# Expert token indices computed for all experts in one pass from the top-2 choices, with the routing-weight chain regrouped and the gather waits recounted

A Trainium2 kernel in raw Bass, reviewed for correctness before it was run.

## The reference

~~~python
import jax, jax.numpy as jnp
from jax import lax
import numpy as np
D_MODEL = 1024
BATCH = 1
SEQ = 256
DEPTH = 2
DEC_BATCH = 8
DEC_SEQ = 4
PAST_LEN = 2048
PAGE_SIZE = 128
N_A_LAYERS = (DEPTH + 1) // 2
N_B_LAYERS = DEPTH // 2
N_VRES = max(N_B_LAYERS - 1, 0)
CHUNK = 128
A_WIDTH = 2 * D_MODEL
A_GROUPS = 8
A_GROUP_DIM = A_WIDTH // A_GROUPS
HEAD_DIM = 64
N_HEADS = D_MODEL // HEAD_DIM
LORA_W = 64
LORA_A = 64
LORA_V = 32
LORA_G = 160
D_FF = 2816
N_EXPERTS = 8
TOP_K = 2
RMS_EPS = 1e-6
LN_EPS = 1e-5
GN_EPS = 64e-5
kernel_name = "gmlp_chunk_rwkv7_hybrid_step"
def _rmsnorm(x, g):
    xf = x.astype(jnp.float32)
    y = xf * lax.rsqrt(jnp.mean(xf * xf, axis=-1, keepdims=True) + RMS_EPS)
    return (y * g.astype(jnp.float32)).astype(x.dtype)
def _layernorm(x, g, b):
    xf = x.astype(jnp.float32)
    xc = xf - jnp.mean(xf, axis=-1, keepdims=True)
    y = xc * lax.rsqrt(jnp.mean(xc * xc, axis=-1, keepdims=True) + LN_EPS)
    return (y * g.astype(jnp.float32) + b.astype(jnp.float32)).astype(x.dtype)
def _chunk_sgu_mix(h, w_in, b_in, ln_g, ln_b, w_s, b_s, w_out):
    bsz, t, _ = h.shape
    L = min(t, CHUNK)
    n_chunks = t // L
    z = jax.nn.gelu(h @ w_in + b_in, approximate=False)
    u, v = jnp.split(z, 2, axis=-1)
    v = _layernorm(v, ln_g, ln_b)
    mask = jnp.tril(jnp.ones((L, L), dtype=bool))
    w_c = jnp.where(mask, w_s[:, :L, :L], 0).astype(v.dtype)
    vc = v.reshape(bsz, n_chunks, L, A_GROUPS, A_GROUP_DIM)
    mixed = jnp.einsum("gts,bcsgd->bctgd", w_c, vc) + b_s[:, :L].T[:, :, None].astype(v.dtype)
    out = u * mixed.reshape(bsz, t, A_WIDTH)
    return out @ w_out, v
def _wkv7_scan(r, decay, k, v, kk, alpha, s0):
    def step(s, inp):
        r_t, w_t, k_t, v_t, kk_t, a_t = inp
        s_kk = jnp.einsum("bhij,bhj->bhi", s, kk_t)
        s = (s * w_t[:, :, None, :]
             - s_kk[..., None] * (kk_t * a_t)[:, :, None, :]
             + v_t[..., None] * k_t[:, :, None, :])
        y = jnp.einsum("bhij,bhj->bhi", s, r_t)
        return s, y
    xs = tuple(jnp.swapaxes(z, 0, 1) for z in (r, decay, k, v, kk, alpha))
    s_last, ys = lax.scan(step, s0, xs)
    return jnp.swapaxes(ys, 0, 1), s_last
def _rwkv7_mix(h, shift0, wkv0, v_first, vres, mu, w_rkv, w0, w1, w2, a0, a1, a2,
               g1, g2, k_k, k_a, r_k, lnx_g, lnx_b, w_out):
    bsz, t, _ = h.shape
    h_prev = jnp.concatenate([shift0[:, None, :].astype(h.dtype), h[:, :-1]], axis=1)
    xx = h_prev - h
    mixed = h[None] + xx[None] * mu[:, None, None, :]
    r, k, v = jnp.einsum("sbtd,sde->sbte", mixed[:3], w_rkv)
    xv, xw, xa, xg = mixed[2], mixed[3], mixed[4], mixed[5]
    w_log = -jax.nn.softplus(-(w0 + jnp.tanh(xw @ w1) @ w2)) - 0.5
    decay = jnp.exp(-jnp.exp(w_log.astype(jnp.float32)))
    if vres is None:
        v_first = v
    else:
        v0, v1, v2 = vres
        v = v + (v_first - v) * jax.nn.sigmoid(v0 + (xv @ v1) @ v2)
    alpha = jax.nn.sigmoid(a0 + (xa @ a1) @ a2)
    g = jax.nn.sigmoid(xg @ g1) @ g2
    def heads(z):
        return z.reshape(bsz, t, N_HEADS, HEAD_DIM).astype(jnp.float32)
    kk = heads(k * k_k)
    kk = kk / jnp.maximum(jnp.sqrt(jnp.sum(kk * kk, axis=-1, keepdims=True)), 1e-12)
    k = k * (1 + (alpha - 1) * k_a)
    rh, kh, vh, ah, wh = heads(r), heads(k), heads(v), heads(alpha), heads(decay)
    y, s_last = _wkv7_scan(rh, wh, kh, vh, kk, ah, wkv0.astype(jnp.float32))
    yc = y - jnp.mean(y, axis=-1, keepdims=True)
    y = yc * lax.rsqrt(jnp.mean(yc * yc, axis=-1, keepdims=True) + GN_EPS)
    y = y.reshape(bsz, t, D_MODEL) * lnx_g.astype(jnp.float32) + lnx_b.astype(jnp.float32)
    bonus = jnp.sum(rh * kh * r_k.astype(jnp.float32), axis=-1, keepdims=True) * vh
    y = (y + bonus.reshape(bsz, t, D_MODEL)).astype(h.dtype)
    out = (y * g) @ w_out
    return out, h[:, -1].astype(shift0.dtype), s_last.astype(wkv0.dtype), v_first
def _swiglu(h, wg, wu, wd):
    return (jax.nn.silu(h @ wg) * (h @ wu)) @ wd
def _moe(h, router, wg, wu, wd):
    shp = h.shape
    xt = h.reshape(-1, D_MODEL)
    logits = (xt @ router).astype(jnp.float32)
    top_v, top_i = lax.top_k(logits, TOP_K)
    top_w = jax.nn.softmax(top_v, axis=-1)
    gates = jnp.sum(jax.nn.one_hot(top_i, N_EXPERTS, dtype=jnp.float32) * top_w[..., None],
                    axis=1).astype(h.dtype)
    y = jnp.zeros_like(xt)
    for e in range(N_EXPERTS):
        y = y + gates[:, e:e + 1] * _swiglu(xt, wg[e], wu[e], wd[e])
    return y.reshape(shp)
def _trunk(x, shift_in, wkv_in, p):
    chunk_v, shift_out, wkv_out = [], [], []
    v_first = None
    for i in range(DEPTH):
        j = i // 2
        h = _rmsnorm(x, p["norm_mix_g"][i])
        if i % 2 == 0:
            y, v_rows = _chunk_sgu_mix(h, p["a_w_in"][j], p["a_b_in"][j], p["a_ln_g"][j],
                                       p["a_ln_b"][j], p["a_w_s"][j], p["a_b_s"][j],
                                       p["a_w_out"][j])
            chunk_v.append(v_rows)
        else:
            vres = None if j == 0 else (p["b_v0"][j - 1], p["b_v1"][j - 1], p["b_v2"][j - 1])
            y, s_row, s_wkv, v_first = _rwkv7_mix(
                h, shift_in[j], wkv_in[j], v_first, vres, p["b_mu"][j], p["b_w_rkv"][j],
                p["b_w0"][j], p["b_w1"][j], p["b_w2"][j], p["b_a0"][j], p["b_a1"][j],
                p["b_a2"][j], p["b_g1"][j], p["b_g2"][j], p["b_k_k"][j], p["b_k_a"][j],
                p["b_r_k"][j], p["b_lnx_g"][j], p["b_lnx_b"][j], p["b_w_out"][j])
            shift_out.append(s_row)
            wkv_out.append(s_wkv)
        x = x + y
        h = _rmsnorm(x, p["norm_ffn_g"][i])
        if i % 2 == 0:
            x = x + _swiglu(h, p["f_w_gate"][j], p["f_w_up"][j], p["f_w_down"][j])
        else:
            x = x + _moe(h, p["m_router"][j], p["m_w_gate"][j], p["m_w_up"][j], p["m_w_down"][j])
    return _rmsnorm(x, p["norm_out_g"]), chunk_v, shift_out, wkv_out
def setup_inputs(seed: int = 0) -> dict:
    key = jax.random.key(seed)
    ks = iter(jax.random.split(key, 64))
    D = D_MODEL
    def nrm(shape, scale):
        return jax.random.normal(next(ks), shape, jnp.float32) * scale
    def uni(shape, lo, hi):
        return jax.random.uniform(next(ks), shape, jnp.float32, lo, hi)
    return {
        "x_prompt": nrm((BATCH, SEQ, D), 1.0),
        "x_sample": nrm((DEC_BATCH, DEC_SEQ, D), 1.0),
        "state_shift": nrm((N_B_LAYERS, DEC_BATCH, D), 1.0),
        "state_wkv": nrm((N_B_LAYERS, DEC_BATCH, N_HEADS, HEAD_DIM, HEAD_DIM), 0.3),
        "norm_mix_g": 1.0 + nrm((DEPTH, D), 0.02),
        "norm_ffn_g": 1.0 + nrm((DEPTH, D), 0.02),
        "norm_out_g": 1.0 + nrm((D,), 0.02),
        "a_w_in": nrm((N_A_LAYERS, D, 2 * A_WIDTH), D ** -0.5),
        "a_b_in": nrm((N_A_LAYERS, 2 * A_WIDTH), 0.02),
        "a_ln_g": 1.0 + nrm((N_A_LAYERS, A_WIDTH), 0.02),
        "a_ln_b": nrm((N_A_LAYERS, A_WIDTH), 0.02),
        "a_w_s": nrm((N_A_LAYERS, A_GROUPS, CHUNK, CHUNK), 0.5 * CHUNK ** -0.5),
        "a_b_s": 1.0 + nrm((N_A_LAYERS, A_GROUPS, CHUNK), 0.1),
        "a_w_out": nrm((N_A_LAYERS, A_WIDTH, D), A_WIDTH ** -0.5),
        "b_mu": uni((N_B_LAYERS, 6, D), 0.0, 1.0),
        "b_w_rkv": nrm((N_B_LAYERS, 3, D, D), D ** -0.5),
        "b_w0": uni((N_B_LAYERS, D), -6.0, -1.0),
        "b_w1": nrm((N_B_LAYERS, D, LORA_W), D ** -0.5),
        "b_w2": nrm((N_B_LAYERS, LORA_W, D), 0.5 * LORA_W ** -0.5),
        "b_a0": nrm((N_B_LAYERS, D), 0.1),
        "b_a1": nrm((N_B_LAYERS, D, LORA_A), D ** -0.5),
        "b_a2": nrm((N_B_LAYERS, LORA_A, D), 0.5 * LORA_A ** -0.5),
        "b_v0": 1.0 + nrm((N_VRES, D), 0.1),
        "b_v1": nrm((N_VRES, D, LORA_V), D ** -0.5),
        "b_v2": nrm((N_VRES, LORA_V, D), 0.5 * LORA_V ** -0.5),
        "b_g1": nrm((N_B_LAYERS, D, LORA_G), D ** -0.5),
        "b_g2": nrm((N_B_LAYERS, LORA_G, D), LORA_G ** -0.5),
        "b_k_k": 0.85 + nrm((N_B_LAYERS, D), 0.02),
        "b_k_a": 1.0 + nrm((N_B_LAYERS, D), 0.02),
        "b_r_k": nrm((N_B_LAYERS, N_HEADS, HEAD_DIM), 0.1),
        "b_lnx_g": 1.0 + nrm((N_B_LAYERS, D), 0.02),
        "b_lnx_b": nrm((N_B_LAYERS, D), 0.02),
        "b_w_out": nrm((N_B_LAYERS, D, D), D ** -0.5),
        "f_w_gate": nrm((N_A_LAYERS, D, D_FF), D ** -0.5),
        "f_w_up": nrm((N_A_LAYERS, D, D_FF), D ** -0.5),
        "f_w_down": nrm((N_A_LAYERS, D_FF, D), D_FF ** -0.5),
        "m_router": nrm((N_B_LAYERS, D, N_EXPERTS), D ** -0.5),
        "m_w_gate": nrm((N_B_LAYERS, N_EXPERTS, D, D_FF), D ** -0.5),
        "m_w_up": nrm((N_B_LAYERS, N_EXPERTS, D, D_FF), D ** -0.5),
        "m_w_down": nrm((N_B_LAYERS, N_EXPERTS, D_FF, D), D_FF ** -0.5),
    }
def reference(x_prompt, x_sample, state_shift, state_wkv, norm_mix_g, norm_ffn_g, norm_out_g,
              a_w_in, a_b_in, a_ln_g, a_ln_b, a_w_s, a_b_s, a_w_out,
              b_mu, b_w_rkv, b_w0, b_w1, b_w2, b_a0, b_a1, b_a2, b_v0, b_v1, b_v2,
              b_g1, b_g2, b_k_k, b_k_a, b_r_k, b_lnx_g, b_lnx_b, b_w_out,
              f_w_gate, f_w_up, f_w_down, m_router, m_w_gate, m_w_up, m_w_down):
    p = dict(norm_mix_g=norm_mix_g, norm_ffn_g=norm_ffn_g, norm_out_g=norm_out_g,
             a_w_in=a_w_in, a_b_in=a_b_in, a_ln_g=a_ln_g, a_ln_b=a_ln_b, a_w_s=a_w_s,
             a_b_s=a_b_s, a_w_out=a_w_out, b_mu=b_mu, b_w_rkv=b_w_rkv, b_w0=b_w0, b_w1=b_w1,
             b_w2=b_w2, b_a0=b_a0, b_a1=b_a1, b_a2=b_a2, b_v0=b_v0, b_v1=b_v1, b_v2=b_v2,
             b_g1=b_g1, b_g2=b_g2, b_k_k=b_k_k, b_k_a=b_k_a, b_r_k=b_r_k, b_lnx_g=b_lnx_g,
             b_lnx_b=b_lnx_b, b_w_out=b_w_out, f_w_gate=f_w_gate, f_w_up=f_w_up,
             f_w_down=f_w_down, m_router=m_router, m_w_gate=m_w_gate, m_w_up=m_w_up,
             m_w_down=m_w_down)
    shift_zero = jnp.zeros((N_B_LAYERS, BATCH, D_MODEL), state_shift.dtype)
    wkv_zero = jnp.zeros((N_B_LAYERS, BATCH, N_HEADS, HEAD_DIM, HEAD_DIM), state_wkv.dtype)
    y_prompt, _, shift_p, wkv_p = _trunk(x_prompt, shift_zero, wkv_zero, p)
    y_sample, chunk_v_s, shift_s, wkv_s = _trunk(x_sample, state_shift, state_wkv, p)
    chunk_v_sample = jnp.stack(chunk_v_s)
    shift_prompt = jnp.stack(shift_p)
    wkv_prompt = jnp.stack(wkv_p)
    shift_sample = jnp.stack(shift_s)
    wkv_sample = jnp.stack(wkv_s)
    return (y_prompt, y_sample, chunk_v_sample, shift_prompt, wkv_prompt, shift_sample, wkv_sample)
_drawn_inputs = setup_inputs
def setup_inputs(seed=0):
    import zlib
    import numpy as np
    out = dict(_drawn_inputs(seed))
    spreads = {}
    factors = {'norm_out_g': 20.319,
     'a_ln_g': 7.74,
     'a_ln_b': 7.889,
     'b_lnx_g': 8.532,
     'b_lnx_b': 18.253,
     'b_k_k': 3.043}
    for name, (base, spread) in spreads.items():
        noise = np.random.default_rng([zlib.crc32(name.encode()), seed]).standard_normal(out[name].shape)
        drawn = base * np.exp(spread * noise) if base else spread * noise
        out[name] = __import__('jax').numpy.asarray(drawn.astype(out[name].dtype))
    for name, factor in factors.items():
        out[name] = (out[name] * factor).astype(out[name].dtype)
    return out
~~~

## The kernel before

This version passed the check below.

Parts that the change does not touch are left out, as marked.

~~~python
from contextlib import ExitStack
import concourse.bass as bass
from concourse import mybir
ALU = mybir.AluOpType
ACT = mybir.ActivationFunctionType
AX_X = mybir.AxisListType.X
F32 = mybir.dt.float32
F32R = mybir.dt.float32r
I32 = mybir.dt.int32
U32 = mybir.dt.uint32
P = 128
D, DC = 1024, 8
NP_, NB, NS = 256, 8, 4
SMP = NB * NS
T = NP_ + SMP
TILES = ((0, 128), (128, 128), (256, 32))
AW, AC = 2048, 16
G = 8
FF, FC = 2816, 22
H, HD = 16, 64
LW, LG = 64, 160
E_, CAP = 8, 96
CH = 64
RMS_EPS, LN_EPS, GN_EPS = 1e-6, 1e-5, 64e-5
DECAY = 0.6065306597126334
LEVELS = (1, 2, 4, 8, 16, 32)
SLOT = 2048
RING = 4
MRING = 8
ARENA = 49328
FRING = 3
HRING = 3
EPIECES = 33
ALL = E_ * EPIECES
def trunk_kernel(nc, a, out):
    with ExitStack() as ctx:
        def sb(name, shape, dt=F32):
            return ctx.enter_context(nc.sbuf_tensor(name, shape, dt))
        def sem(name):
            return ctx.enter_context(nc.semaphore(name))
        banks = [ctx.enter_context(nc.psum_tensor(f"bank{i}", [P, 512], F32)) for i in range(8)]
# ... lines 42 to 51 left out
        with nc.sbuf_tensor("arena", [P, ARENA], F32) as arena:
            pass
        with ExitStack() as ff:
            def sbf(name, shape, dt=F32R):
                return ff.enter_context(nc.sbuf_tensor(name, shape, dt))
# ... lines 57 to 63 left out
        with ExitStack() as first:
            def sba(name, shape, dt=F32R):
                return first.enter_context(nc.sbuf_tensor(name, shape, dt))
# ... lines 67 to 75 left out
        with ExitStack() as second:
            def sbb(name, shape, dt=F32R):
                return second.enter_context(nc.sbuf_tensor(name, shape, dt))
# ... lines 79 to 84 left out
        with ExitStack() as third:
            third.enter_context(nc.sbuf_tensor("skip_f", [P, 19712], F32))
            vP = third.enter_context(nc.sbuf_tensor("vP", [P, AC, T], F32))
        with ExitStack() as fourth:
            def sbd(name, shape, dt=F32R):
                return fourth.enter_context(nc.sbuf_tensor(name, shape, dt))
# ... lines 91 to 99 left out
        with nc.sbuf_tensor("ytk", [P, 3, 2, D], F32) as ytk:
# ... lines 101 to 112 left out
        Dh = nc.dram_tensor("token_rows", (T, D), F32, kind="Internal").ap()
        Dy = nc.dram_tensor("expert_rows", (E_ * CAP + 1, D), F32, kind="Internal").ap()
# ... lines 115 to 121 left out
        B = [RING * SLOT + DC * T * k for k in range(10)]
        TOK = B[9] + DC * T
        CHN = TOK + 9 * D
        VEC_ROWS = [("norm_mix_g", 16), ("norm_ffn_g", 16), ("norm_out_g", 8), ("a_b_in", 32),
# ... lines 126 to 131 left out
        VEC_N = at
# ... lines 133 to 155 left out
        QR = view(B[4], 2 * DC * T, "p (c r t) -> p c r t", c=DC, r=2)
        kT, vfT, aT, dT = tokens(B[6]), tokens(B[7]), tokens(B[8]), tokens(B[9])
        WA = 62
# ... lines 159 to 170 left out
        MS = view(0, RING * SLOT, "p (s i h t) -> p s i h t", s=4, i=2, h=H)
        KL, BL, KA, BA = range(4)
        XT = view(B[0], 2 * D, "p (i h t) -> p i h t", i=2, h=H)
        X = view(B[0] + 2048, D, "p (h t) -> p h t", h=H)
# ... lines 175 to 202 left out
        SB = slice(SMP, 2 * SMP)
        wkvo = view(CHN + 1024 + 4 * T, 512, "p (c j) -> p c j", c=DC)
        def eview(off, n, pattern=None, parts=P, **kw):
            return view(off, n, pattern, parts=parts, mem=emem, **kw)
        tri = eview(0, P)
# ... lines 208 to 224 left out
        ost2 = eview(rbase + 486, 3)
        lnT, rinvT, first_w = eview(760, 3), eview(764, 3), eview(768, 3)
        gainB = rows2[:, 0, :]
        hrow = (yS[:, :], rows2[:, 1, :], ytk_rest[:, :])
        r_first = DC + 3 * 5 + 3 + 3 * 5
        SwT = view(CHN + 6848, T, parts=CAP)
        got = (rows2[:, 0, :], rows2[:, 1, :], ytk_rest)
        LAST = E_ - 1
        psel = eview(rbase + 368, 48, "p (i k e) -> p i k e", i=3, k=2)
        S = {}
        for name in """const pool_order vec_in x_in wsS_in vec_ready tr_ready xt_ready sq_ready
            norm_sum rms_ready rinv_ready h_ready f_hi f_lo f_xh f_xl bias_lo sq_sum gr_ready ws_tr ws_copied ws_masked z_ready gelu_done
            v_tr v_evac v_aggr std_ready v_rstd v_norm mix_ready mix_done ao_ready ffg_ready ffu_ready
            sg_ready hf_ready fd_ready masks end_tr end_rows shift_out xx_ready mx_ready
            lo1_ready lo1_done lo2_ready lo2_done kvr_ready kvr_done kk_raw kk_sq kn_ready kn_root kk_chain
            rk_ready rb_ready bon_ready scan_ready pc_ready tk_tr tk_act sc_ready ms_ready xt0_ready
            xt_tr x0_ready t1_ready t1_done x_ready x_done w1_ready w1_act w1_dve u_ready u_act u_dve s_ready s_scaled
            s_done y_part y_ready y_done st_out nat_in q_out gn_mean gn_yc gn_sq gn_var
            gn_root gn_add g_ready yg_ready wo_ready r_const edge_rows r_logit r_chain r_exp r_sel r_pos r_most x0_rows x0_high
# ... lines 244 to 248 left out
        W_LO, X_HI, X_LO = 40, AC, DC + AC
# ... lines 250 to 295 left out
        F_GU, FPIECES = 24, 38
        KV, KV_HI, KV_XH, KV_XL = 65, 78, 46, 54
# ... lines 298 to 307 left out
        def norm_add(k, sq):
            for c in range(1, DC - 1):
                nc.gpsimd.wait_ge(S["sq_ready"], DC * (k - 1) + c + 1)
                if c > 1:
                    nc.gpsimd.wait_ge(S["sq_sum"], (DC - 2) * (k - 1) + c - 1)
                nc.gpsimd.tensor_tensor(sq[:, 0, :], sq[:, 0, :], sq[:, c, :], ALU.add).then_inc(S["sq_sum"], 1)
        def norm_square(k, sq, c):
            nc.scalar.wait_ge(S["xt_ready"], DC * k + c + 1)
# ... lines 316 to 361 left out
        Q_PE = ("q_score", "q_x0", "q_t1", "q_x2", "q_s0", "q_qs", "q_w1", "q_u", "q_y", "q_st")
        Q_ACT = {"q_x0": "q_x0c", "q_t1": "q_t1c", "q_s0": "q_s0c", "q_w1": "q_w1c", "q_u": "q_uc", "q_st": "q_so"}
        Q_DVE = {"q_xt0": "q_xt0d", "q_x2": "q_x2c", "q_y": "q_yc"}
# ... lines 365 to 416 left out
        SILU_AT = (2, 6, 10, 14, 18, 21)
        MULT_AT = (4, 8, 12, 16, 20, 22)
        HID_AT = (6, 10, 14, 18, 21, 23)
        TRANSPOSE_AT = (5, 9, 13, 17, 20, 22)
        BON = (6, 7, 0, 1, 2, 3, 6, 7)
        GATE_AT = (0, 4, 8, 12, 16, 20)
        UP_AT = (2, 6, 10, 14, 18, 21)
        ADD_AT = (14, 17, 20, 23, 26, 29)
        ROWS_AT = (5, 6, 7, 0, 1, 3)
        FIRST_AT = (2, 6, 7, 5)
# ... lines 427 to 446 left out
        def _(sp):
# ... lines 448 to 460 left out
            stream(RING, RING + 2)
            sp.dma_start(lnG, a["a_ln_g"].to_broadcast([P, AW])).then_inc(S["rows_in"], 16)
            sp.dma_start(lnB, a["a_ln_b"].to_broadcast([P, AW])).then_inc(S["rows_in"], 16)
            sp.dma_start(bsB[:, :, 0:P], a["a_b_s"].to_broadcast([P, G, P])).then_inc(S["rows_in"], 16)
            sp.dma_start(router, a["m_router"][0].rearrange("(k p) e -> p k e", p=P)).then_inc(S["rows_in"], 16)
            stream(RING + 2, 24)
# ... lines 467 to 475 left out
            for p in range(DC):
                rows = a["state_wkv"][0, :, 2 * p:2 * p + 2].rearrange("(q x) h i j -> x i q h j", x=2)
                for x in range(2):
                    for h2 in range(2):
                        sp.dma_start(nat[p][64 * x:64 * x + 64, :, h2], rows[x][:, :, h2]).then_inc(S["nat_in"], 16)
            for st in steps:
                if st == ("xl", 1, 5):
# ... lines 483 to 487 left out
                if st[0] == "q_st":
# ... lines 489 to 491 left out
                    for x in range(2):
                        for h2 in range(2):
                            sp.dma_start(rows[x][:, :, h2], nat[p][64 * x:64 * x + 64, :, h2]).then_inc(S["q_out"], 16)
            sp.wait_ge(S["end_rows"], 3)
            sp.dma_start(out["wkv_prompt"][0, 0].rearrange("(c h) i j -> (h i) c j", h=2), wkvo).then_inc(S["st_out"], 16)
# ... lines 497 to 542 left out
        def _(pool):
# ... lines 544 to 630 left out
            for c in range(DC):
                g.tensor_scalar(bonT[:, c, :], bonT[:, c, :], vcol("b_lnx_b", c), None, ALU.add).then_inc(S["gn_add"], 1)
            pool.wait_ge(S["gn_add"], DC)
            pool.wait_ge(S["sc_ready"], 16)
# ... lines 635 to 654 left out
            g.iota(exp_i, pattern=[[1, E_]], base=0, channel_multiplier=0,
                   allow_small_or_imprecise_dtypes=True).then_inc(S["r_const"], 1)
            g.memset(chosen, 0.0).then_inc(S["r_const"], 1)
            g.memset(place, 0.0).then_inc(S["r_const"], 1)
            for i in range(3):
                g.iota(tokid[:, i:i + 1], pattern=[[0, 1]], base=P * i, channel_multiplier=1,
                       allow_small_or_imprecise_dtypes=True).then_inc(S["r_const"], 1)
            g.memset(pk, 0.0).then_inc(S["r_const"], 1)
            g.memset(topf, 0.0).then_inc(S["r_const"], 1)
            pool.wait_ge(S["rows_in"], 64)
            pool.wait_ge(S["vec_ready"], 2)
# ... lines 666 to 672 left out
            for c in range(DC):
                pool.wait_ge(S["r_chain"], c + 1)
                g.tensor_tensor(yT[:, c, :], yT[:, c, :], bonT[:, c, :], ALU.add).then_inc(S["gn_add"], 1)
            q_wait(pool, "q_so", DC - 1)
            pool.dma_start(gainB, a["norm_ffn_g"][1:2, :].to_broadcast([P, D])).then_inc(S["edge_rows"], 16)
            norm_add(3, tokens(B[9]))
            pool.wait_ge(S["edge_rows"], 64)
            pool.wait_ge(S["hrow_out"], 48)
            def e_round(rd):
                for e in range(0 if rd else 1, E_):
                    pool.wait_ge(S["e_it"], rd * E_ + e)
                    if rd or e >= 2:
                        pool.wait_ge(S["e_xtr"], rd * 2 * E_ + 2 * (e - 1))
                    g.indirect_dma_start(out=xrow[:, e % 2, :], out_offset=None, in_=Dh[:, :],
                                         in_offset=bass.IndirectOffsetOnAxis(ap=ixi[0:CAP, e:e + 1], axis=0)) \
                        .then_inc(S["e_rows"], 16)
                pool.wait_ge(S["c_idx"], rd + 1)
                if rd:
                    pool.wait_ge(S["e_yout"], rd * 16 * E_ + 16 * LAST)
                    pool.wait_ge(S["e_piece"], rd * ALL + ALL)
                else:
                    pool.wait_ge(S["e_yout"], 16 * LAST)
                    pool.wait_ge(S["e_xtr"], 2 * E_)
                rows = (E_ if rd else LAST) * CAP + 1
                for i, (_, n) in enumerate(TILES):
# ... lines 698 to 713 left out
        def _(act):
# ... lines 715 to 879 left out
            for n in range(18):
# ... lines 881 to 883 left out
                dst = Kk[SB, 2] if (m, i) == (1, 2) else tok[0:rows, (0, 2, 1)[m], i]
                s_.activation(dst[:, 512 * q:512 * q + 512], banks[4 + n % 2][0:rows, :], ACT.Copy).then_inc(S["tk_act"], 1)
            for st in steps:
                k = st[0]
# ... lines 888 to 975 left out
            def e_x_high(rd, e):
                for j in range(2):
                    act.wait_ge(S["e_xtr"], rd * 2 * E_ + (2 * e + j + 1))
                    s_.activation(xgH[:, 4 * j:4 * j + 4, CAP * (e % 2):CAP * (e % 2) + CAP],
                                  banks[2 + j][:, 0:4 * CAP].rearrange("p (c s) -> p c s", c=4),
# ... lines 981 to 1010 left out
            for rows, lo, hi in ((P, 0, 2), (SMP, 2, 3)):
                s_.activation(rinvT[0:rows, lo:hi], lnT[0:rows, lo:hi], ACT.Exp, scale=-0.5).then_inc(S["rinv_ready"], 1)
            for n in range(2, 6):
                row_evict(n)
            act.wait_ge(S["r_sel"], 6)
            act.wait_ge(S["rinv_ready"], 4)
            for i, (_, n) in enumerate(TILES):
                s_.activation(wts[0:n, i, 1:2], wts[0:n, i, 0:1], ACT.Exp, scale=rinvT[0:n, i:i + 1]).then_inc(S["r_exp"], 1)
            s_.preload_act_table_set("silu_and_others")
            e_w_high(0, 2)
            e_x_high(0, 0)
            def e_round(rd):
# ... lines 1023 to 1026 left out
                for g in range(ALL):
# ... lines 1028 to 1045 left out
                    if main(rd) and e == LAST and i == 10:
                        act.wait_ge(S["last_sx"], 4)
                        s_.activation(SwT, banks[2][0:CAP, 0:T], ACT.Copy).then_inc(S["last_sx"], 1)
                    if main(rd) and e == LAST and i == 24:
# ... lines 1050 to 1099 left out
        def _(dve):
# ... lines 1101 to 1139 left out
            def v_scale(i):
# ... lines 1141 to 1145 left out
                v.scalar_tensor_tensor(out=vtok[0:n, i, :], in0=vtok[0:n, i, :], scalar=lnrs[0:n, i, 1:2],
                                       in1=lnB[0:n, :], op0=ALU.mult, op1=ALU.add).then_inc(S["v_norm"], 1)
            def x_columns(c):
                dve.wait_ge(S["tr_ready"], DC + 3 + c)
# ... lines 1150 to 1156 left out
            for n in range(1, 32):
# ... lines 1158 to 1181 left out
                if n == 23:
                    dve.wait_ge(S["std_ready"], 6)
                    for i, (_, m) in enumerate(TILES):
                        v.reciprocal(lnrs[0:m, i, 1:2], lnrs[0:m, i, 0:1]).then_inc(S["v_rstd"], 1)
                    v_scale(2)
                if n in (25, 27):
# ... lines 1188 to 1214 left out
            for c in range(DC):
# ... lines 1216 to 1219 left out
                dve.wait_ge(S["ao_ready"], c + 1)
                v.tensor_tensor(xT[:, c, :], banks[c % 4][:, 0:T], xT[:, c, :], ALU.add).then_inc(S["xt_ready"], 1)
                if c:
                    f_x_low(c - 1)
            f_x_low(DC - 1)
            def f_down(c):
                dve.wait_ge(S["fd_ready"], 2 * c + 2)
                v.tensor_tensor(sgF[:, c % 4, :], banks[c % 4][:, 0:T], rinv[:, :], ALU.mult).then_inc(S["gr_ready"], 1)
                dve.wait_ge(S["gr_ready"], FC + c + 1)
                v.tensor_tensor(xT[:, c, :], sgF[:, c % 4, :], xT[:, c, :], ALU.add).then_inc(S["xt_ready"], 1)
            for n in range(FPIECES):
                if n == 1:
                    dve.wait_ge(S["rms_ready"], 1)
                    v.reciprocal(rinv[:, :], rt[:, :]).then_inc(S["rinv_ready"], 1)
                    dve.wait_ge(S["rinv_ready"], 1)
                if n % 2 == 1 and n < 22:
# ... lines 1236 to 1272 left out
            def mix(n, i):
                for c in range(DC):
                    v.scalar_tensor_tensor(out=mixbuf[n % 2][:, c, :], in0=xxT[:, c, :], scalar=vcol("b_mu", 8 * i + c),
                                           in1=hT[:, c, :], op0=ALU.mult, op1=ALU.add).then_inc(S["mx_ready"], 1)
            def kv_w_low(j):
                dve.wait_ge(S["f_hi"], KV_HI + j + 1)
# ... lines 1279 to 1312 left out
            for c in range(DC):
                v.tensor_tensor_scan(out=t1T[:, c, :], data0=segm, data1=dT[:, c, :], initial=0.0,
                                     op0=ALU.mult, op1=ALU.add).then_inc(S["scan_ready"], 1)
            dve.wait_ge(S["scan_ready"], DC)
            v.tensor_tensor(dT, t1T, dT, ALU.subtract).then_inc(S["scan_ready"], 1)
# ... lines 1318 to 1365 left out
            for st in steps:
# ... lines 1367 to 1404 left out
                elif k == "s":
# ... lines 1406 to 1408 left out
                    if c:
                        dve.wait_ge(S["s_scaled"], c)
                        v.tensor_tensor(St[:, (c + 1) % 2], bank, St[:, (c + 1) % 2], ALU.add).then_inc(S["s_done"], 1)
                    else:
                        v.tensor_copy(St[:, 1], bank).then_inc(S["s_done"], 1)
# ... lines 1414 to 1429 left out
                elif k == "q_y":
                    g_ = st[1]
                    q_wait(dve, "q_y", g_)
                    v.tensor_tensor(yT[:, 4 * g_:4 * g_ + 4, NP_:T], banks[7][:, 0:128].rearrange("p (q t) -> p q t", q=4),
                                    Qs[:, :, 1, :], ALU.add).then_inc(S["q_dve"], 1)
                elif k == "gm":
                    c = st[1]
                    dve.wait_ge(S["gn_mean"], c + 1)
                    v.scalar_tensor_tensor(out=yT[:, c, :], in0=banks[2 + c % 2][:, 0:T], scalar=-1.0 / HD, in1=yT[:, c, :],
                                           op0=ALU.mult, op1=ALU.add).then_inc(S["gn_yc"], 1)
                elif k == "gx":
                    gn_scale(0)
# ... lines 1442 to 1453 left out
            for c in range(DC):
                if c == 6:
                    e_w_low(0, 0)
                dve.wait_ge(S["wo_ready"], c + 1)
                v.tensor_tensor(xT[:, c, :], banks[(c + 4) % 8][:, 0:T], xT[:, c, :], ALU.add).then_inc(S["xt_ready"], 1)
            chain = [DC]
            def step(ins):
                chain[0] += 1
                ins.then_inc(S["r_chain"], 1)
            def steps_done():
                dve.wait_ge(S["r_chain"], chain[0])
            def link(ins):
                step(ins)
                steps_done()
# ... lines 1468 to 1484 left out
            for i, (_, n) in enumerate(TILES):
                v.scalar_tensor_tensor(out=chosen[0:n, i, 0:8], in0=exp_i[0:n, :], scalar=topf[0:n, i, 1:2],
                                       in1=oh1[0:n, i, 0:8], op0=ALU.is_equal, op1=ALU.add).then_inc(S["r_sel"], 1)
            for i, (_, n) in enumerate(TILES):
                v.tensor_tensor(wts[0:n, i, 0:1], top[0:n, i, 1:2], top[0:n, i, 0:1], ALU.subtract).then_inc(S["r_sel"], 1)
            dve.wait_ge(S["rinv_ready"], 4)
            dve.wait_ge(S["r_sel"], 3)
            for i, (_, n) in enumerate(TILES):
                v.tensor_tensor(first_w[0:n, i:i + 1], chosen[0:n, i, 0:1], rinvT[0:n, i:i + 1], ALU.mult).then_inc(S["r_sel"], 1)
            e_w_low(0, 1)
            dve.wait_ge(S["r_pos"], 1)
            for i, (_, n) in enumerate(TILES):
                step(v.tensor_copy(place[0:n, i, 0:8], banks[4][0:n, 32 + 8 * i:40 + 8 * i]))
            steps_done()
            dve.wait_ge(S["r_sel"], 9)
            for i, (_, n) in enumerate(TILES):
                v.tensor_scalar(Sx[0:n, i, 0:CAP], slots_i[0:n, :], place[0:n, i, 0:1], first_w[0:n, i:i + 1],
                                ALU.is_equal, ALU.mult).then_inc(S["e_sx"], 1)
            def e_slots(rd, e):
                if main(rd) and e == 2:
                    dve.wait_ge(S["e_xtr"], 2)
                elif not main(rd) or e > 2:
                    dve.wait_ge(S["e_ix"], rd * E_ + (e - 2))
                o = CAP * (e % 2)
                for i, (_, n) in enumerate(TILES):
                    v.tensor_scalar(Sx[0:n, i, o:o + CAP], slots_i[0:n, :], place[0:n, i, e:e + 1],
                                    chosen[0:n, i, e:e + 1], ALU.is_equal, ALU.mult).then_inc(S["e_sx"], 1)
            def e_index(rd, e):
                dve.wait_ge(S["e_ix"], rd * E_ + e)
                v.tensor_copy(ixi[0:CAP, e:e + 1], banks[3][0:CAP, 500:501]).then_inc(S["e_it"], 1)
            v.reduce_max(most[:, 0:1], banks[4][:, 64:72], AX_X).then_inc(S["r_most"], 1)
            dve.wait_ge(S["r_most"], 1)
            v.tensor_copy(most_i, most[:, 0:1]).then_inc(S["r_most"], 1)
            def e_x_low(rd, e):
                for j in range(2):
                    dve.wait_ge(S["e_xga"], rd * 2 * E_ + (2 * e + j + 1))
                    o = CAP * (e % 2)
                    v.tensor_tensor(xgL[:, 4 * j:4 * j + 4, o:o + CAP],
                                    banks[2 + j][:, 0:4 * CAP].rearrange("p (c s) -> p c s", c=4),
# ... lines 1524 to 1531 left out
            def c_index(rd):
                base = 0 if main(rd) else rd * 4 + 1
                trash = (LAST if main(rd) else E_) * CAP
                v.tensor_scalar(pk1, pk, 0.0, None, ALU.is_ge).then_inc(S["c_chain"], 1)
                dve.wait_ge(S["c_chain"], base + 1)
                v.scalar_tensor_tensor(out=pk2, in0=pk, scalar=float(CAP), in1=pk1, op0=ALU.is_lt, op1=ALU.mult) \
                    .then_inc(S["c_chain"], 1)
                v.scalar_tensor_tensor(out=pk3, in0=topf[:, :, 0:2], scalar=float(CAP), in1=pk, op0=ALU.mult,
                                       op1=ALU.add).then_inc(S["c_chain"], 1)
                dve.wait_ge(S["c_chain"], base + 3)
                if main(rd):
# ... lines 1543 to 1547 left out
                dve.wait_ge(S["c_chain"], base + (5 if main(rd) else 4))
                v.tensor_scalar(ci, pk1, float(trash), None, ALU.add).then_inc(S["c_idx"], 1)
            def last_slots():
                for i, (_, n) in enumerate(TILES):
                    for k in range(2):
                        v.scalar_tensor_tensor(out=w7[0:n, k, i:i + 1], in0=topf[0:n, i, k:k + 1], scalar=float(LAST),
                                               in1=wts[0:n, i, 3 + k:4 + k], op0=ALU.is_equal, op1=ALU.mult) \
                            .then_inc(S["o_next"], 1)
                dve.wait_ge(S["o_next"], 6)
                for i, (_, n) in enumerate(TILES):
                    v.tensor_tensor(w7[0:n, 2, i:i + 1], w7[0:n, 0, i:i + 1], w7[0:n, 1, i:i + 1], ALU.add).then_inc(S["o_next"], 1)
                dve.wait_ge(S["o_next"], 9)
                for i, (_, n) in enumerate(TILES):
                    v.tensor_scalar(Sx[0:n, i, 0:CAP], Sx[0:n, i, CAP:2 * CAP], w7[0:n, 2, i:i + 1], None, ALU.mult) \
                        .then_inc(S["last_sx"], 1)
            def add_got(j):
                i, k = j // 2, j % 2
                n = TILES[i][1]
                dve.wait_ge(S["c_in"], 16 * (j + 1))
                if k:
                    dve.wait_ge(S["c_add"], j)
                v.scalar_tensor_tensor(out=xtk[0:n, i, :], in0=got[j % 3][0:n, :], scalar=wts[0:n, i, 3 + k:4 + k],
                                       in1=xtk[0:n, i, :], op0=ALU.mult, op1=ALU.add).then_inc(S["c_add"], 1)
            def add_last(hf):
                for i in range(3):
                    add_half(hf, i)
            def add_half(hf, i):
                n = TILES[i][1]
                dve.wait_ge(S["last_sx"], (6, 9)[hf] + i + 1)
                v.tensor_tensor(xtk[0:n, i, 512 * hf:512 * hf + 512], banks[(0, 2, 6)[i] + hf][0:n, :],
                                xtk[0:n, i, 512 * hf:512 * hf + 512], ALU.add).then_inc(S["c_add"], 1)
            def last_gain(i):
                n = TILES[i][1]
# ... lines 1581 to 1583 left out
            def combine(rd):
                for i, (_, n) in enumerate(TILES):
                    for k in range(2):
                        dve.wait_ge(S["c_in"], rd * 96 + 96)
                        if k:
                            dve.wait_ge(S["c_add"], rd * 6 + 6 + (2 * i + 1))
                        v.scalar_tensor_tensor(out=xtk[0:n, i, :], in0=ytk[0:n, i, k, :], scalar=wts[0:n, i, 3 + k:4 + k],
                                               in1=xtk[0:n, i, :], op0=ALU.mult, op1=ALU.add).then_inc(S["c_add"], 1)
            def weights_chain():
                for i, (_, n) in enumerate(TILES):
                    dve.wait_ge(S["r_exp"], 3)
                    link(v.tensor_scalar(wts[0:n, i, 2:3], wts[0:n, i, 1:2], 1.0, None, ALU.add))
                    link(v.reciprocal(wts[0:n, i, 3:4], wts[0:n, i, 2:3]))
                    link(v.tensor_tensor(wts[0:n, i, 4:5], wts[0:n, i, 1:2], wts[0:n, i, 3:4], ALU.mult))
                    for k in range(2):
                        link(v.scalar_tensor_tensor(out=psel[0:n, i, k, :], in0=exp_i[0:n, :], scalar=topf[0:n, i, k:k + 1],
                                                    in1=place[0:n, i, 0:8], op0=ALU.is_equal, op1=ALU.mult,
                                                    accum_out=pk[0:n, i, k:k + 1]))
            def token_row(i):
                n = TILES[i][1]
                dve.wait_ge(S["h_act"], 6)
                dve.wait_ge(S["edge_rows"], 64)
                v.scalar_tensor_tensor(out=hrow[i][0:n, :], in0=xtk[0:n, i, :], scalar=rinvT[0:n, i:i + 1],
                                       in1=gainB[0:n, :], op0=ALU.mult, op1=ALU.mult).then_inc(S["h_dve"], 1)
            e_w_low(0, 2)
            for hf in range(2):
                dve.wait_ge(S["x0_rows"], hf + 1)
                dve.wait_ge(S["edge_rows"], 64)
                v.tensor_tensor(hS[:, hf, :], banks[6 + hf][0:CAP, :],
                                gainB[0:CAP, 512 * hf:512 * hf + 512], ALU.mult).then_inc(S["x0_high"], 1)
            e_x_low(0, 0)
            def e_round(rd):
                if not main(rd):
                    e_slots(rd, 0)
                    e_index(rd, 0)
                    e_w_low(rd, 0)
                    e_w_low(rd, 1)
                    e_x_low(rd, 0)
                    c_index(rd)
                for g in range(ALL):
                    e, i = g // EPIECES, g % EPIECES
                    if main(rd) and g in (3, 5, 7):
                        token_row((g - 3) // 2)
                    if main(rd) and g == 10:
                        weights_chain()
                    if main(rd) and g == 12:
                        c_index(rd)
                    if i == 0 and e:
                        e_result(rd, e - 1)
                    if i in MULT_AT:
                        q = MULT_AT.index(i)
                        w = 512 if q < 5 else 256
                        dve.wait_ge(S["e_piece"], rd * ALL + g)
                        dve.wait_ge(S["e_sg"], rd * 6 * E_ + (6 * e + q + 1))
                        if not main(rd) or 6 * e + q >= 2:
                            dve.wait_ge(S["e_htr"], rd * 6 * E_ + (6 * e + q - 1))
                        v.tensor_tensor(hS[:, q % 2, 0:w], banks[1][0:CAP, 0:w], sgE[:, 0:w], ALU.mult) \
                            .then_inc(S["e_he"], 1)
                    if i in HID_AT:
                        q = HID_AT.index(i)
                        nb = 4 if q < 5 else 2
                        dve.wait_ge(S["e_hh"], rd * 6 * E_ + (6 * e + q + 1))
                        v.tensor_tensor(hL[:, 4 * q:4 * q + nb, :], banks[6 + q % 2][:, 0:nb * CAP]
                                        .rearrange("p (j s) -> p j s", j=nb), hH[:, 4 * q:4 * q + nb, :].bitcast(F32),
                                        ALU.subtract).then_inc(S["e_hl"], 1)
                    if i == 5 and e < E_ - 1:
                        e_slots(rd, e + 1)
                    if i == 9 and e < E_ - 1:
                        e_index(rd, e + 1)
                    if main(rd) and e == LAST:
                        if i == 5:
                            last_slots()
                        if i in ADD_AT:
                            add_got(ADD_AT.index(i))
                    if i == 27 and e < E_ - 1:
                        e_x_low(rd, e + 1)
                    if g + 2 < ALL and not (main(rd) and g == 0):
                        e_w_low(rd, g + 2)
# ... lines 1662 to 1667 left out
            with dve.If(dve.value_load(most_i[0:1, 0:1], min_val=0, max_val=T) > CAP):
                add_last(0)
                add_last(1)
                with dve.Fori(0, 2) as ps:
                    dve.wait_ge(S["c_add"], ps * 6 + 12)
                    dve.wait_ge(S["c_in"], ps * 96 + 96)
                    v.tensor_scalar(place, place, float(-CAP), None, ALU.add).then_inc(S["o_next"], 1)
                    v.tensor_scalar(pk, pk, float(-CAP), None, ALU.add).then_inc(S["o_next"], 1)
                    dve.wait_ge(S["o_next"], 2 * ps + 11)
                    e_round(ps + 1)
                for i, (_, n) in enumerate(TILES):
                    dve.wait_ge(S["o_std"], 2 * i + 2)
                    v.reciprocal(ost[0:n, 2, i:i + 1], ost[0:n, 1, i:i + 1]).then_inc(S["r_chain"], 1)
                    dve.wait_ge(S["r_chain"], r_first + i + 1)
                    v.scalar_tensor_tensor(out=ytk[0:n, i, 0, :], in0=xtk[0:n, i, :], scalar=ost[0:n, 2, i:i + 1],
# ... lines 1683 to 1700 left out
        def _(pe):
# ... lines 1702 to 1846 left out
            def project(bank, w, x, ks, inc, first_wait=None):
                for k in range(ks):
                    if first_wait is not None:
                        pe.wait_ge(S["mx_ready"], first_wait + k + 1)
                    mm = t.matmul(bank, w(k), x[:, k, :], start=(k == 0), stop=(k == ks - 1))
# ... lines 1852 to 1948 left out
            BOTH = (slice(0, 64), slice(64, 128))
            CROSSED = (BOTH, BOTH[::-1])
# ... lines 1951 to 2308 left out
                    lhs = tri[0:n, 0:n] if j == i else ones[0:nj, 0:n]
                    t.matmul(banks[4][0:n, 32 + 8 * i:40 + 8 * i], lhs, chosen[0:nj, j, 0:8],
                             start=first, stop=(j == i), skip_group_check=True)
                    first = False
            for j in range(3):
                nj = TILES[j][1]
                mm = t.matmul(banks[4][:, 64:72], ones[0:nj, :], chosen[0:nj, j, 0:8], start=False, stop=(j == 2),
                              skip_group_check=True)
            mm.then_inc(S["r_pos"], 1)
            def e_index(rd, e):
                pe.wait_ge(S["e_sx"], rd * 3 * E_ + 3 * (e + 1))
                o = CAP * (e % 2)
                for i, (_, rows) in enumerate(TILES):
                    mm = t.matmul(banks[3][0:CAP, 500:501], Sx[0:rows, i, o:o + CAP], tokid[0:rows, i:i + 1],
                                  start=(i == 0), stop=(i == 2))
                mm.then_inc(S["e_ix"], 1)
            row_transposes(5)
            pe.wait_ge(S["e_sx"], 3)
            for hf in range(2):
                pe.wait_ge(S["h_act"], 3 * hf + 3)
                for i, (_, n) in enumerate(TILES):
                    mm = t.matmul(banks[6 + hf][0:CAP, :], Sx[0:n, i, 0:CAP], xtk[0:n, i, 512 * hf:512 * hf + 512],
                                  start=(i == 0), stop=(i == 2))
                mm.then_inc(S["x0_rows"], 1)
            def e_tokens(rd, e):
                if not main(rd) or e:
                    pe.wait_ge(S["e_rows"], rd * 16 * E_ + 16 * e)
                for c in range(DC):
# ... lines 2337 to 2341 left out
                    if c % 4 == 3:
                        mm.then_inc(S["e_xtr"], 1)
            def product(dst, lhs, rhs, start, stop):
                for m, (l, r) in enumerate(((0, 0), (0, 1), (1, 0))):
# ... lines 2346 to 2363 left out
            def last_combine(hf):
                for t_, (t0, n) in enumerate(TILES):
                    t.matmul(banks[(0, 2, 6)[t_] + hf][0:n, :], SwT[:, t0:t0 + n], yS[0:CAP, 512 * hf:512 * hf + 512],
                             start=True, stop=True).then_inc(S["last_sx"], 1)
            def last_down(g):
                if g % EPIECES == 31:
                    down(g, 0, 0)
                    return down(g, 1, 0)
                down(g, 0, 0)
                down(g, 1, 0).then_inc(S["last_sx"], 1)
                down(g - 1, 0, 1)
                down(g - 1, 1, 1)
                pe.wait_ge(S["last_sx"], 5)
                pe.wait_ge(S["e_ya"], E_)
                last_combine(0)
                down(g, 0, 1)
                return down(g, 1, 1)
            def e_round(rd):
                if not main(rd):
                    e_index(rd, 0)
                e_tokens(rd, 0)
                for g in range(ALL):
                    e, i = g // EPIECES, g % EPIECES
                    o = CAP * (e % 2)
                    if main(rd) and g < 2:
                        pe.wait_ge(S["e_xgd"], g + 1)
                    elif i == 0:
                        pe.wait_ge(S["e_xgd"], rd * 2 * E_ + 2 * (e + 1))
                    if i in GATE_AT and (not main(rd) or e or i):
# ... lines 2393 to 2412 left out
                            if i == 32:
                                mm.then_inc(S["e_piece"], 2)
                            continue
                        for k in range(2):
                            for hf in range(2):
                                mm = down(g, k, hf)
                    mm.then_inc(S["e_piece"], 1)
                    if i in TRANSPOSE_AT:
                        e_hidden(rd, e, TRANSPOSE_AT.index(i))
                    if i == 6 and e < E_ - 1:
                        e_index(rd, e + 1)
                    if i == 25 and e < E_ - 1:
                        e_tokens(rd, e + 1)
                    if main(rd) and e == LAST and i == 8:
                        pe.wait_ge(S["last_sx"], 3)
                        for t_, (t0, n) in enumerate(TILES):
                            mm = t.transpose(banks[2][0:CAP, t0:t0 + n], Sx[0:n, t_, 0:CAP], ident[0:n, 0:n])
                        mm.then_inc(S["last_sx"], 1)
                if main(rd):
                    pe.wait_ge(S["e_yd"], E_)
# ... lines 2433 to 2438 left out
OUTS = {"y_prompt": (1, NP_, D), "y_sample": (NB, NS, D), "chunk_v": (1, NB, NS, AW), "shift_prompt": (1, 1, D),
        "wkv_prompt": (1, 1, H, HD, HD), "shift_sample": (1, NB, D), "wkv_sample": (1, NB, H, HD, HD)}
def kernel(**inputs):
# ... lines 2442 to 2446 left out
    for name, value in inputs.items():
# ... lines 2448 to 2451 left out
        a[name] = nc.dram_tensor(name, value.shape, mybir.dt.from_np(value.dtype), kind="ExternalInput").ap()
    out = {name: nc.dram_tensor("out_" + name, shape, F32, kind="ExternalOutput").ap() for name, shape in OUTS.items()}
# ... lines 2454 to 2457 left out
~~~

## The change

Each expert used to build its own one-hot slot matrix, run three small matmuls and copy one index column. The new version builds, once per round, a slot one-hot per token and choice (`choice_slots`) and, in the main round only, a token-number row per choice (`choice_tokens`). Six matmuls into `banks[3][0:CAP, 500:508]` then give the index columns of all eight experts together. This removes work from DVE and PE inside the expert loop, collapses the serial links of `weights_chain`, and lets Pool fetch an expert's rows as soon as an `xrow` half is free.

~~~diff
--- before.py
+++ after.py
@@ -230,8 +230,9 @@
         SwT = view(CHN + 6848, T, parts=CAP)
         got = (rows2[:, 0, :], rows2[:, 1, :], ytk_rest)
         LAST = E_ - 1
         psel = eview(rbase + 368, 48, "p (i k e) -> p i k e", i=3, k=2)
+        tsel = eview(rbase + 416, 48, "p (i k e) -> p i k e", i=3, k=2)
         S = {}
         for name in """const pool_order vec_in x_in wsS_in vec_ready tr_ready xt_ready sq_ready
             norm_sum rms_ready rinv_ready h_ready f_hi f_lo f_xh f_xl bias_lo sq_sum gr_ready ws_tr ws_copied ws_masked z_ready gelu_done
             v_tr v_evac v_aggr std_ready v_rstd v_norm mix_ready mix_done ao_ready ffg_ready ffu_ready
@@ -679,9 +680,9 @@
             pool.wait_ge(S["edge_rows"], 64)
             pool.wait_ge(S["hrow_out"], 48)
             def e_round(rd):
                 for e in range(0 if rd else 1, E_):
-                    pool.wait_ge(S["e_it"], rd * E_ + e)
+                    pool.wait_ge(S["e_it"], rd + 1)
                     if rd or e >= 2:
                         pool.wait_ge(S["e_xtr"], rd * 2 * E_ + 2 * (e - 1))
                     g.indirect_dma_start(out=xrow[:, e % 2, :], out_offset=None, in_=Dh[:, :],
                                          in_offset=bass.IndirectOffsetOnAxis(ap=ixi[0:CAP, e:e + 1], axis=0)) \
@@ -1499,20 +1500,22 @@
             dve.wait_ge(S["r_sel"], 9)
             for i, (_, n) in enumerate(TILES):
                 v.tensor_scalar(Sx[0:n, i, 0:CAP], slots_i[0:n, :], place[0:n, i, 0:1], first_w[0:n, i:i + 1],
                                 ALU.is_equal, ALU.mult).then_inc(S["e_sx"], 1)
-            def e_slots(rd, e):
-                if main(rd) and e == 2:
-                    dve.wait_ge(S["e_xtr"], 2)
-                elif not main(rd) or e > 2:
-                    dve.wait_ge(S["e_ix"], rd * E_ + (e - 2))
-                o = CAP * (e % 2)
+            def choice_tokens():
                 for i, (_, n) in enumerate(TILES):
-                    v.tensor_scalar(Sx[0:n, i, o:o + CAP], slots_i[0:n, :], place[0:n, i, e:e + 1],
-                                    chosen[0:n, i, e:e + 1], ALU.is_equal, ALU.mult).then_inc(S["e_sx"], 1)
-            def e_index(rd, e):
-                dve.wait_ge(S["e_ix"], rd * E_ + e)
-                v.tensor_copy(ixi[0:CAP, e:e + 1], banks[3][0:CAP, 500:501]).then_inc(S["e_it"], 1)
+                    for k in range(2):
+                        v.scalar_tensor_tensor(out=tsel[0:n, i, k, :], in0=exp_i[0:n, :], scalar=topf[0:n, i, k:k + 1],
+                                               in1=tokid[0:n, i:i + 1].to_broadcast([n, E_]), op0=ALU.is_equal,
+                                               op1=ALU.mult).then_inc(S["e_sx"], 1)
+            def choice_slots():
+                for i, (_, n) in enumerate(TILES):
+                    for k in range(2):
+                        v.tensor_scalar(Sx[0:n, i, CAP * k:CAP * k + CAP], slots_i[0:n, :], pk[0:n, i, k:k + 1], None,
+                                        ALU.is_equal).then_inc(S["e_sx"], 1)
+            def e_index(rd):
+                dve.wait_ge(S["e_ix"], rd + 1)
+                v.tensor_copy(ixi[0:CAP, :], banks[3][0:CAP, 500:500 + E_]).then_inc(S["e_it"], 1)
             v.reduce_max(most[:, 0:1], banks[4][:, 64:72], AX_X).then_inc(S["r_most"], 1)
             dve.wait_ge(S["r_most"], 1)
             v.tensor_copy(most_i, most[:, 0:1]).then_inc(S["r_most"], 1)
             def e_x_low(rd, e):
@@ -1557,10 +1560,10 @@
                 for i, (_, n) in enumerate(TILES):
                     v.tensor_tensor(w7[0:n, 2, i:i + 1], w7[0:n, 0, i:i + 1], w7[0:n, 1, i:i + 1], ALU.add).then_inc(S["o_next"], 1)
                 dve.wait_ge(S["o_next"], 9)
                 for i, (_, n) in enumerate(TILES):
-                    v.tensor_scalar(Sx[0:n, i, 0:CAP], Sx[0:n, i, CAP:2 * CAP], w7[0:n, 2, i:i + 1], None, ALU.mult) \
-                        .then_inc(S["last_sx"], 1)
+                    v.tensor_scalar(Sx[0:n, i, 0:CAP], slots_i[0:n, :], place[0:n, i, LAST:LAST + 1], w7[0:n, 2, i:i + 1],
+                                    ALU.is_equal, ALU.mult).then_inc(S["last_sx"], 1)
             def add_got(j):
                 i, k = j // 2, j % 2
                 n = TILES[i][1]
                 dve.wait_ge(S["c_in"], 16 * (j + 1))
@@ -1589,17 +1592,24 @@
                             dve.wait_ge(S["c_add"], rd * 6 + 6 + (2 * i + 1))
                         v.scalar_tensor_tensor(out=xtk[0:n, i, :], in0=ytk[0:n, i, k, :], scalar=wts[0:n, i, 3 + k:4 + k],
                                                in1=xtk[0:n, i, :], op0=ALU.mult, op1=ALU.add).then_inc(S["c_add"], 1)
             def weights_chain():
+                dve.wait_ge(S["r_exp"], 3)
                 for i, (_, n) in enumerate(TILES):
-                    dve.wait_ge(S["r_exp"], 3)
-                    link(v.tensor_scalar(wts[0:n, i, 2:3], wts[0:n, i, 1:2], 1.0, None, ALU.add))
-                    link(v.reciprocal(wts[0:n, i, 3:4], wts[0:n, i, 2:3]))
-                    link(v.tensor_tensor(wts[0:n, i, 4:5], wts[0:n, i, 1:2], wts[0:n, i, 3:4], ALU.mult))
+                    step(v.tensor_scalar(wts[0:n, i, 2:3], wts[0:n, i, 1:2], 1.0, None, ALU.add))
                     for k in range(2):
-                        link(v.scalar_tensor_tensor(out=psel[0:n, i, k, :], in0=exp_i[0:n, :], scalar=topf[0:n, i, k:k + 1],
+                        step(v.scalar_tensor_tensor(out=psel[0:n, i, k, :], in0=exp_i[0:n, :], scalar=topf[0:n, i, k:k + 1],
                                                     in1=place[0:n, i, 0:8], op0=ALU.is_equal, op1=ALU.mult,
                                                     accum_out=pk[0:n, i, k:k + 1]))
+                choice_tokens()
+                steps_done()
+                for i, (_, n) in enumerate(TILES):
+                    step(v.reciprocal(wts[0:n, i, 3:4], wts[0:n, i, 2:3]))
+                choice_slots()
+                steps_done()
+                for i, (_, n) in enumerate(TILES):
+                    step(v.tensor_tensor(wts[0:n, i, 4:5], wts[0:n, i, 1:2], wts[0:n, i, 3:4], ALU.mult))
+                steps_done()
             def token_row(i):
                 n = TILES[i][1]
                 dve.wait_ge(S["h_act"], 6)
                 dve.wait_ge(S["edge_rows"], 64)
@@ -1613,10 +1623,10 @@
                                 gainB[0:CAP, 512 * hf:512 * hf + 512], ALU.mult).then_inc(S["x0_high"], 1)
             e_x_low(0, 0)
             def e_round(rd):
                 if not main(rd):
-                    e_slots(rd, 0)
-                    e_index(rd, 0)
+                    choice_slots()
+                    e_index(rd)
                     e_w_low(rd, 0)
                     e_w_low(rd, 1)
                     e_x_low(rd, 0)
                     c_index(rd)
@@ -1627,8 +1637,10 @@
                     if main(rd) and g == 10:
                         weights_chain()
                     if main(rd) and g == 12:
                         c_index(rd)
+                    if main(rd) and g == 13:
+                        e_index(rd)
                     if i == 0 and e:
                         e_result(rd, e - 1)
                     if i in MULT_AT:
                         q = MULT_AT.index(i)
@@ -1645,12 +1657,8 @@
                         dve.wait_ge(S["e_hh"], rd * 6 * E_ + (6 * e + q + 1))
                         v.tensor_tensor(hL[:, 4 * q:4 * q + nb, :], banks[6 + q % 2][:, 0:nb * CAP]
                                         .rearrange("p (j s) -> p j s", j=nb), hH[:, 4 * q:4 * q + nb, :].bitcast(F32),
                                         ALU.subtract).then_inc(S["e_hl"], 1)
-                    if i == 5 and e < E_ - 1:
-                        e_slots(rd, e + 1)
-                    if i == 9 and e < E_ - 1:
-                        e_index(rd, e + 1)
                     if main(rd) and e == LAST:
                         if i == 5:
                             last_slots()
                         if i in ADD_AT:
@@ -2314,14 +2322,14 @@
                 nj = TILES[j][1]
                 mm = t.matmul(banks[4][:, 64:72], ones[0:nj, :], chosen[0:nj, j, 0:8], start=False, stop=(j == 2),
                               skip_group_check=True)
             mm.then_inc(S["r_pos"], 1)
-            def e_index(rd, e):
-                pe.wait_ge(S["e_sx"], rd * 3 * E_ + 3 * (e + 1))
-                o = CAP * (e % 2)
+            def e_index(rd):
+                pe.wait_ge(S["e_sx"], rd * 6 + 15)
                 for i, (_, rows) in enumerate(TILES):
-                    mm = t.matmul(banks[3][0:CAP, 500:501], Sx[0:rows, i, o:o + CAP], tokid[0:rows, i:i + 1],
-                                  start=(i == 0), stop=(i == 2))
+                    for k in range(2):
+                        mm = t.matmul(banks[3][0:CAP, 500:500 + E_], Sx[0:rows, i, CAP * k:CAP * k + CAP], tsel[0:rows, i, k, :],
+                                      start=(i == 0 and k == 0), stop=(i == 2 and k == 1))
                 mm.then_inc(S["e_ix"], 1)
             row_transposes(5)
             pe.wait_ge(S["e_sx"], 3)
             for hf in range(2):
@@ -2379,9 +2387,9 @@
                 down(g, 0, 1)
                 return down(g, 1, 1)
             def e_round(rd):
                 if not main(rd):
-                    e_index(rd, 0)
+                    e_index(rd)
                 e_tokens(rd, 0)
                 for g in range(ALL):
                     e, i = g // EPIECES, g % EPIECES
                     o = CAP * (e % 2)
@@ -2418,10 +2426,10 @@
                                 mm = down(g, k, hf)
                     mm.then_inc(S["e_piece"], 1)
                     if i in TRANSPOSE_AT:
                         e_hidden(rd, e, TRANSPOSE_AT.index(i))
-                    if i == 6 and e < E_ - 1:
-                        e_index(rd, e + 1)
+                    if main(rd) and g == 11:
+                        e_index(rd)
                     if i == 25 and e < E_ - 1:
                         e_tokens(rd, e + 1)
                     if main(rd) and e == LAST and i == 8:
                         pe.wait_ge(S["last_sx"], 3)
~~~

## The check

The check is the build for the chip, then a run in the instruction-level simulator with its race detector on. The run must end, and the outputs must be finite and agree with the reference within bounds. The ways it can end:

A. it passes
B. a data race: two accesses to the same memory (SBUF, PSUM or DRAM) that nothing orders, a PSUM bank conflict among them
C. a semaphore race: a wait that different increments can meet, or an increment or clear that is not ordered with a wait and can change what the wait sees
D. deadlock or hang: instructions wait on each other for ever, whether the build finds the cycle, the simulator stops, or the run times out
E. NaN or inf turns up in an output or on the way
F. wrong values: finite, but they differ from the reference by more than the check allows
G. a read of memory that was never written or still holds another tile's data, or an access out of bounds
H. the build refuses the kernel: no space, an operand or instruction that the hardware rules do not allow, or a check of the builder such as low-precision accumulation
I. the chip stops the program with an error

## The review, before the run

**Index algebra.** `Sx[n,i,k,s] = (slots == pk)` and `tsel[n,i,k,e] = (e == topf) * tokid`. Summed over i, k and n, they give the token in slot s of expert e, and 0 for an empty slot as before. `pk` is `place` at the chosen expert. Later rounds subtract CAP from `pk`, so only `choice_slots` must be rerun. Token numbers stay below 288, so fp32 holds them exactly.

**Counts.**
- `e_sx` is 3 (first expert) + 6 + 6 = 15 in the main round, then 6 per round. This matches `rd * 6 + 15`.
- `e_ix` and `e_it` rise by one per round, matching `rd + 1`.
- `r_chain` takes 3 + 6 + 3 + 3 = 15 steps, as before, so `r_first` holds.

**Same-engine order on DVE.** `pk` and `wts` column 2 are closed by the first `steps_done()`. The reciprocals are closed by the second and the products by the third.

**Sx reuse.** The weighted first-expert slots are read by the `x0_rows` matmuls, and DVE waits for both before `e_round`. `last_slots` rewrites `Sx[..., 0:CAP]` after DVE waited on `e_ix`. In the overflow rounds, `last_sx` covers the transposes and `e_ix` covers the earlier index matmuls. Using `place[..., LAST]` with `w7` is right, because `w7` is zero for tokens that did not choose that expert.

**Bank 3.** PE has waited for `e_xgd` 2 before piece 11, so the first expert's columns have been read. `e_tokens(0, 1)` follows a gather that follows `e_it`, so DVE's copy precedes the next write. Columns 500:508 fit the bank.

**Deadlock.** PE at g = 11 needs DVE's g = 10 work, and DVE at g = 13 needs PE's g = 11. Low weight parts run two pieces ahead, so no cycle forms.

**tsel and tokid.** `tsel` takes rbase+416..463, between `psel` and `ost2` at 486. The rest of that layout is not shown. `tokid` is now read by DVE. Pool writes it before the `topf` memset, which DVE must already be ordered after.

**Gathers: least trust.** Every expert-row gather increments the single semaphore `e_rows` by 16, and PE waits `rd * 16 * E_ + 16 * e`.

Before, gather 2 waited for `e_it` 2. That came from DVE's copy, after PE's `e_index(0, 2)` at piece 39, after `e_tokens(0, 1)` at piece 25 had passed `e_rows >= 16`. The per-expert index chain therefore kept one gather in flight.

Now `pool.wait_ge(S["e_it"], rd + 1)` is met once for the whole round. For e = 1 in the main round no other wait applies. For e = 2 the only other wait is `e_xtr >= 2`, which expert 0's transposes met before the loop. Pool issues gathers 1 and 2 back to back into the two halves of `xrow`.

PE's `e_rows >= 16` can then be met by gather 2, or by part of each, while `xrow[:, 1]` is incomplete. The pattern continues. Gather 3 waits only for `e_xtr >= 4`, and nothing says gather 2 has landed, yet PE waits for 32.

The Trainium skill's page on DMA says that DMAs from one queue are not ordered in completion and that each in-flight buffer needs its own semaphore. The buffers are safe against overwriting through `e_xtr`, but the meaning of the count is lost. `combine` waits for the full `rd * 96 + 96` before its first use of several gathers, which avoids this ambiguity. `add_got` uses intermediate counts, but Pool's side of it is not shown. If the simulator treats one queue as FIFO, the change passes.

Chances: A 28, B 6, C 55, D 2, E 1, F 3, G 2, H 2, I 1.

Forecast: C

## The result

The version failed with a semaphore race.

~~~text
SemaphoreRace: PE (I-16987) waits for semaphore $212 e_rows >= 16, which can be met by Pool (I-2323) (incremented it to 16) and also by Pool (I-2328) (incremented it to 32): on hardware the wait may pass after either.
~~~

## The repair

A later version passed the same check. Against the failing version:

~~~diff
--- before.py
+++ after.py
@@ -676,18 +676,20 @@
                 g.tensor_tensor(yT[:, c, :], yT[:, c, :], bonT[:, c, :], ALU.add).then_inc(S["gn_add"], 1)
             q_wait(pool, "q_so", DC - 1)
             pool.dma_start(gainB, a["norm_ffn_g"][1:2, :].to_broadcast([P, D])).then_inc(S["edge_rows"], 16)
             norm_add(3, tokens(B[9]))
             pool.wait_ge(S["edge_rows"], 64)
             pool.wait_ge(S["hrow_out"], 48)
             def e_round(rd):
                 for e in range(0 if rd else 1, E_):
                     pool.wait_ge(S["e_it"], rd + 1)
+                    if rd or e >= 2:
+                        pool.wait_ge(S["e_rows"], rd * 16 * E_ + 16 * (e - 1))
                     if rd or e >= 2:
                         pool.wait_ge(S["e_xtr"], rd * 2 * E_ + 2 * (e - 1))
                     g.indirect_dma_start(out=xrow[:, e % 2, :], out_offset=None, in_=Dh[:, :],
                                          in_offset=bass.IndirectOffsetOnAxis(ap=ixi[0:CAP, e:e + 1], axis=0)) \
                         .then_inc(S["e_rows"], 16)
                 pool.wait_ge(S["c_idx"], rd + 1)
                 if rd:
                     pool.wait_ge(S["e_yout"], rd * 16 * E_ + 16 * LAST)
                     pool.wait_ge(S["e_piece"], rd * ALL + ALL)
~~~

## Why

**The fault.** All expert-row gathers on Pool increment one semaphore with `.then_inc(S["e_rows"], 16)`. PE's `e_tokens` tells them apart only by the count, with `pe.wait_ge(S["e_rows"], rd * 16 * E_ + 16 * e)`. That works only if gather e + 1 starts after gather e has delivered its full 16.

**What kept the order before.** No printed line stated this requirement. It followed from the per-expert wait `pool.wait_ge(S["e_it"], rd * E_ + e)`. In the main round gather 2 needed `e_it` 2, which DVE's `e_index(0, 2)` raises at piece 42. That copy waited for PE's `e_index(0, 2)` at piece 39. On PE this follows `e_tokens(0, 1)` at piece 25, which had already waited for `e_rows` 16. So gather 2 was issued only after PE's wait for 16 had passed.

**What the change did.** The semaphore `e_it` is now raised once per round for all experts, and Pool waits `pool.wait_ge(S["e_it"], rd + 1)`. The order of events in the main round is:

1. `e_it` reaches 1, and Pool issues the gather for e = 1.
2. For e = 2, `e_it >= 1` already holds. The remaining wait is `e_xtr >= 2 * (2 - 1) = 2`, met by expert 0's two increments. PE issues those in `e_tokens(rd, 0)`, before the piece loop.
3. Pool issues the gather for e = 2 while the first may still be in flight.
4. At piece 25 PE runs `e_tokens(0, 1)` and waits for `e_rows >= 16`.

The main round skips e = 0, so the first two gathers bring the count to 16 and 32. Those are the values in the tool's message: the wait for 16 "can be met by Pool (I-2323) (incremented it to 16) and also by Pool (I-2328) (incremented it to 32)".

The same overlap continues. Gather 3 needs `e_xtr >= 4`, which says expert 1's rows were transposed, not that gather 2 has landed.

**The repair.** The added line is `pool.wait_ge(S["e_rows"], rd * 16 * E_ + 16 * (e - 1))`.

- In the main round it holds gather 2 until 16, gather 3 until 32, and so on.
- In round 1 gather 0 waits for 128 − 16 = 112, which is exactly the seven gathers of the main round. Gather 1 then waits for 128.

Every expert-row gather therefore starts only when all earlier ones have landed, and each threshold of PE can be met by one gather alone. This is a cure: it restores a real order at the DMA issuer and does not merely quiet the check. The price is that one gather is in flight at a time, so part of the early fetching that the change opened up is given back.

**What needed no repair.** The one-pass index itself (`choice_tokens`, `choice_slots`, the six matmuls), the regrouped `weights_chain`, the new `last_slots` form and the `tsel` placement are untouched by the repair, and the repaired version passed. The `e_xtr` wait remains necessary, but it protects the `xrow` halves against overwriting, not the meaning of the count.

A semaphore for each half of `xrow` might keep two gathers in flight, because `e_xtr` already holds gather e behind the reading of gather e − 2. It would need its thresholds recounted for the skipped e = 0. Not run.

**Not settled.** The message names one wait. Whether the later waits of `e_tokens` would have been reported too is not shown, nor whether any value would have come out wrong.

## On a chip

Yes, it can do harm: the Trainium skill's page on DMA says each of the 16 DMA engines adds its own 1, and that with two transfers in flight on one semaphore the later one's early increments can fill the earlier one's count, with stale data observed on trn2. PE could then transpose rows of `xrow[:, 1]` that have not landed. In the main round the wait for 16 stands at piece 25 and the first two gathers can start around piece 13, so it may seldom show there, but no line guarantees that; this kernel was not run on a chip.

## The review in hindsight

The review was right in letter and in cause. The deciding step was to ask what had kept the gathers apart before the change: "The per-expert index chain therefore kept one gather in flight." It traced that order through pieces 25 and 39. It then put numbers into the new waits and found that `e_it` is met once for the whole round and that `e_xtr >= 2` is met by expert 0.

It named the pair of gathers and the wait for 16 that the tool later reported. It also separated two questions that are easy to merge: whether the buffer half may be overwritten, which `e_xtr` answers, and which gather the count stands for, which nothing answered any more.

The remark "If the simulator treats one queue as FIFO, the change passes" left the checker's rule open. The result closed it: two gathers issued by the same engine are not taken to complete in order.

## What to carry to other kernels

When a change merges or removes a per-trip wait, list every order that the wait supplied indirectly, not only the data it was named for. If several DMAs increment one semaphore and a consumer waits for intermediate counts, check that each DMA beyond a waited count is issued only after that full count has arrived or that wait has passed, or give each in-flight buffer its own semaphore and check the same for the DMAs that share it. A wait that protects a buffer against overwriting does not by itself show that an earlier transfer into another buffer has landed.
